# A change to a kernel

A Trainium2 kernel in raw Bass. Each change is traced through the code before it is run; then its result is given, and at the end why.

## The inputs

From the reference program:

~~~python
D_MODEL = 1024
BATCH = 1
SEQ = 512
DEPTH = 1
N_MIXERS = 2
N_META = 16
FOX_HEADS = 16
FOX_HEAD_DIM = D_MODEL // FOX_HEADS
FOX_Q_BLOCK = 128
HGRN_EXPAND = 128
HGRN_HEADS = D_MODEL // HGRN_EXPAND
HGRN_DK = HGRN_EXPAND
HGRN_DV = D_MODEL // HGRN_HEADS
HGRN_CHUNK = 64
FFN_HIDDEN = -(-8 * D_MODEL // (3 * 256)) * 256
N_FOX = (DEPTH + N_MIXERS - 1) // N_MIXERS
N_HGRN = DEPTH // N_MIXERS
EPS = 1e-6
CHUNK = 64
D_CONV = D_MODEL
CONV_K = 31
SSM_EXPAND = 2
D_INNER = SSM_EXPAND * D_MODEL
SSM_HEADDIM = 64
SSM_HEADS = D_INNER // SSM_HEADDIM
SSM_GROUPS = 4
SSM_HPG = SSM_HEADS // SSM_GROUPS
SSM_STATE = 128
SSM_CONV_K = 4
N_BRANCHES = 2
IN_GLU = 2 * D_CONV
IN_Z = D_INNER
IN_XBC = D_INNER + 2 * SSM_GROUPS * SSM_STATE
IN_DT = SSM_HEADS
IN_GATE = N_BRANCHES * D_MODEL
D_IN_PROJ = IN_GLU + IN_Z + IN_XBC + IN_DT + IN_GATE
MOE_GROUPS = 8
MOE_EXPERTS_PER_GROUP = 8
N_EXPERTS = MOE_GROUPS * MOE_EXPERTS_PER_GROUP
MOE_TOP_K = 2
D_FF_EXPERT = D_MODEL // 2
def setup_inputs(seed=0):
    out = dict(first_inputs(seed))
    for name, value in second_inputs(seed + 1).items():
        if name != "x":
            out[name + "_2"] = value
    return out
def setup_inputs(seed=0):
    import zlib
    import numpy as np
    out = dict(_drawn_inputs(seed))
    spreads = {}
    factors = {'attn_norm': 6.557,
     'ffn_norm': 3.544,
     'fox_q_norm': 8.0,
     'fox_k_norm': 8.0,
     'b_ada_2': 2.958,
     'norm1_g_2': 7.913,
     'cv_dw_b_2': 8.0,
     'cv_ln_g_2': 8.0,
     'cv_ln_b_2': 8.0,
     'ssm_conv_b_2': 8.0,
     'd_skip_2': 168.803,
     'ssm_norm_g_2': 8.0,
     'norm2_g_2': 6.317,
     'b_grp_2': 8.0,
     'b_er_2': 8.0,
     'final_g_2': 23.86}
    for name, (base, spread) in spreads.items():
        noise = np.random.default_rng([zlib.crc32(name.encode()), seed]).standard_normal(out[name].shape)
        drawn = base * np.exp(spread * noise) if base else spread * noise
        out[name] = jnp.asarray(drawn.astype(out[name].dtype))
    for name, factor in factors.items():
        out[name] = (out[name] * factor).astype(out[name].dtype)
    return out
~~~

## The kernel

This version passes the check below. Parts that the changes do not touch are left out, as marked.

~~~python
from collections import namedtuple
from contextlib import ExitStack
import numpy as np
import concourse.bass as bass
from concourse import mybir
F32 = mybir.dt.float32
U32 = mybir.dt.uint32
I32 = mybir.dt.int32
F32R = mybir.dt.float32r
ALU = mybir.AluOpType
ACT = mybir.ActivationFunctionType
AX = mybir.AxisListType.X
# ... lines 13 to 18 left out
NE = 64
# ... lines 20 to 24 left out
CONST_COLS = [("ident", 128), ("ones", 128), ("bones", 128), ("ustrict", 128), ("cmask", 128), ("smask", 128),
              ("iota8", 8), ("iota64", 64), ("tok", 4), ("eps", 1), ("sel4", 1), ("sel16", 16), ("half", 1), ("val", 8), ("one_eps", 2), ("eps2", 1), ("halves", 2)]
# ... lines 27 to 33 left out
        out[name] = (at, n)
        at += n
    return out, at
CO, CN = offsets(CONST_COLS)
PO, PN = offsets(PARAM_COLS)
NG = 6
HALVES = [(0, 12), (12, 10)]
SEGL = [(0, 512), (512, 16)]
SEGT = [(0, 512)]
DMA_SEMS = ["const", "in0", "in1", "in2", "in3", "param", "ol", "c_d", "nck0", "nck1", "w0", "w1", "xa0", "xa1", "xa2", "xb0", "xb1", "xb2",
            "spill", "sgs0", "sgs1", "yspill", "ysp0", "ysp1", "y01", "ymix", "sgb", "x2b", "rw", "n2d0", "n2d1", "scat",
            "xg0", "xg1", "yo0", "yo1", "g2", "g2b", "acs_d", "ab0", "ab1", "ab2", "out"]
SEMS = ["sq", "sq_used", "dg", "lo_p", "lo_d", "hn", "hnm", "hn_hi", "sc", "gr_hi", "gr_lo", "gr_used",
# ... lines 47 to 53 stand in the diff
SLOT_OF = (1, 0, 2)
Use = namedtuple("Use", "bank n full free ap")
Split = namedtuple("Split", "hi lo ready")
Gran = namedtuple("Gran", "load cols nk raw_at")
Load = namedtuple("Load", "parts slot value")
class Banks:
    def __init__(self, ps, full, free):
        self.ps, self.full, self.free = ps, full, free
        self.turn, self.count, self.uses = 0, [0] * 8, {}
    def take(self, *key, bank=None, skip=()):
        if bank is None:
            while self.turn % 8 in skip:
                self.turn += 1
# ... lines 67 to 75 left out
        self.engine, self.seen = engine, {}
    def wait_ge(self, sem, value):
        if self.seen.get(id(sem), 0) < value:
            self.seen[id(sem)] = value
            self.engine.wait_ge(sem, value)
class Count:
    def __init__(self, sem):
        self.sem, self.n = sem, 0
    def next(self):
        self.n += 1
        return self.sem
# ... lines 87 to 109 left out
    before, after = (sum(n for at, n in GATE_STEPS.items() if at < end) // 8 for end in (m, m + 1))
# ... lines 111 to 122 left out
def bank_table(ps):
# ... lines 124 to 146 left out
        for tt in range(4):
# ... lines 148 to 159 left out
    ps.before = list(ps.count)
# ... lines 161 to 169 left out
    ps.turn = 0
# ... lines 171 to 174 left out
    for half, (k0, nk) in enumerate(HALVES):
# ... lines 176 to 204 left out
    for tt in range(4):
# ... lines 206 to 270 left out
    for tt in range(4):
        t("lg", tt)
    held = {ps("lg", tt).bank for tt in range(4)}
    for nt in range(2, 8):
        t("mo", nt, skip=held)
        if nt in (5, 6):
            for tt in (0, 1) if nt == 5 else (2, 3):
                t("tok", tt, 0, skip=held)
    t("n2", skip=held)
    for tt in range(4):
        t("tok", tt, 1, skip=held)
    t("pos")
    t("list")
    t("rowl", bank=ps.turn % 8)
    t("ov")
    def gather(q):
        t("mx", q, 0)
        t("mx", q, 1)
# ... lines 289 to 298 stand in the diff
            t("mh", NE - 1)
        if n >= 2:
            t("my", n - 2)
    for tt in range(4):
        for half in range(2):
            t("sum", tt, half, bank=(4 + 2 * tt + half) % 8)
def weight_table(a, RG, RR, wf, wdt, sem):
    loads, grans, filled = [], [], [0, 0]
    def load(*parts):
        slot = len(loads) % 2
        ap = RG[:, slot * WC:(slot + 1) * WC]
        out = []
        for off, (nk, n), src in parts:
            out.append((ap[:, off:off + nk * n].rearrange("p (k n) -> p k n", k=nk), src))
        filled[slot] += 16 * (len(out) if loads else 2)
        loads.append(Load(out, sem[f"w{slot}"], filled[slot]))
# ... lines 315 to 321 left out
    def rows(w, c0):
        ap = load((0, (8, 512), wrows(w, 0, 8, c0, 512))).rearrange("p (k n) -> p k n", k=8)
        for j in range(4):
            grans.append((len(loads) - 1, ap[:, 2 * j:2 * j + 2, :]))
# ... lines 326 to 349 left out
    rows(fw, 2048)
    rows(fw, 2560)
# ... lines 352 to 372 left out
        for half in range(2):
# ... lines 374 to 418 left out
    for half, (k0, nk) in enumerate(HALVES):
# ... lines 420 to 446 left out
def build_program(nc, a):
    with ExitStack() as ctx:
        sem = {n: ctx.enter_context(nc.semaphore(n)) for n in DMA_SEMS + SEMS}
        osem = {n: ctx.enter_context(nc.semaphore("o_" + n)) for n in LOOP_SEMS}
        full = [ctx.enter_context(nc.semaphore(f"full{b}")) for b in range(8)]
        free = [ctx.enter_context(nc.semaphore(f"free{b}")) for b in range(8)]
        parts = {}
        for name, off, n in [(f"r{off}", off, n) for off, n in PARTS_AT] + [("ring_r", 32768 + 2 * WC, 2 * WC), *((f"expert{i}", 12288 + 3 * WC * i, 3 * WC) for i in range(3))]:
            with ExitStack() as under:
                if off:
                    under.enter_context(nc.sbuf_tensor("before_" + name, [128, off], F32))
                parts[name] = under.enter_context(nc.sbuf_tensor(name, [128, n], F32 if name.startswith("expert") else F32R))
        A = ctx.enter_context(nc.sbuf_tensor("arena", [128, 32768], F32))
# ... lines 460 to 462 left out
        SCR = ctx.enter_context(nc.sbuf_tensor("scr", [128, 1640], F32))
        CBM = ctx.enter_context(nc.sbuf_tensor("cbm", [128, 512], F32))
        ST = ctx.enter_context(nc.sbuf_tensor("stat", [128, 16], F32))
        PS = ctx.enter_context(nc.psum_tensor("ps", [128, 8, 512], F32))
        RR = parts["ring_r"]
        PSF = PS[:, :, :].rearrange("p a b -> p (a b)")
        ps = Banks(PS, full, free)
# ... lines 470 to 479 left out
        def view(off, *dims):
            v = A[:, off:off + int(np.prod(dims))]
            if len(dims) == 2:
                v = v.rearrange("p (a b) -> p a b", a=dims[0])
            return v
# ... lines 485 to 494 left out
        TMP = [SCR[:, 0:528], SCR[:, 528:1056]]
        RST = SCR[:, 1056:1584]
        ACC = RST
        MEAN = CBM[:, :]
        SC = SCR[:, 1584:1592]
        MOD = SCR[:, 1592:1640]
        ADAP = view(30080, 1, 512)[:, 0, :]
        hT = view(0, 8, L)
# ... lines 503 to 506 left out
        kT, v = view(8448, 8, L), view(13696, 4, D)
        vm = view(31184, 1, D)[:, 0, :]
        SEL8 = A[:, 32208:32336]
        qT = view(17792, 8, T)
        oH, oL = parts_at(8448, 8)[:, :, 0:T], parts_at(17792, 8)
        FL = view(23872, 4, L)[0:16]
        cT = FL[:, 0, :]
        NCK = [view(21888 + 1824 * i, 2, 912) for i in range(2)]
        PB = [(SCR, 0), (A, 1056), (A, 0)]
        PT = [view(12672, 2, 512), view(2112, 2, 512)]
        PF = [A[:, 25536 + 128 * i:25664 + 128 * i] for i in range(2)]
        PTM = A[:, 3136:3648]
        GB = [A[:, 3648:4160], A[:, 32240:32752], A[:, 30080:30592], SCR[:, 1056:1568]]
# ... lines 520 to 526 left out
        x2 = view(28672, 8, T)
        n1H, n1L = parts_at(0, 8), parts_at(4096, 8)
        UW = T + 30
        u_rows, cv = view(8192, 8, UW), view(12528, 8, T)
        cvH, cvL = parts_at(8192, 8), parts_at(12528, 8)
        ymix = view(28672, 8, T)
        Bf, Cf, Bt = view(18432, 4, T), view(20480, 4, T), view(22528, 4, 512)
        RAW = [A[:, at:at + 515] for at in (24576, 25092, 16640)] + [SCR[:, 0:515]]
        DT = view(25632, 4, T)[0:32]
        dtT, acsT = DT[:, 0, :], DT[:, 2, :]
        ALOG = P("alog", 0, 32)
        TK = view(27680, 5, 128)
        SGS = [A[:, 17408 + 512 * i:17920 + 512 * i] for i in range(2)]
        xsf, xdt, yT = view(8192, 4, T), view(10240, 4, 512), view(28672, 8, T)
# ... lines 541 to 544 left out
        MB = [view(12288, 2, 512), view(17408, 2, 512), view(26656, 2, 512)]
        CB2 = cols(CBM[:, :], 1).broadcast_to([128, 2, 512])
        ymix2, x2b, y01, SG = view(24576, 8, T), view(0, 8, T), view(8192, 8, T), view(20480, 8, T)
        yH, yL = [parts_at(12288, 8), parts_at(4096, 8)], [parts_at(8192, 8), parts_at(28672, 8)]
        mH, mL = parts_at(16384, 8), parts_at(24576, 8)
        RW = cols(SCR[:, 0:576], 8)
        RWG, RBC = view(9584, 8, 72), A[:, 10608:10680]
        SH2, SC2 = MOD[:, 24:32], SC
        LG = view(8768, 4, 72)
        gmax, gidx, emax, eidx, eg, el8 = (view(9088 + o, 4, 8) for o in (0, 32, 64, 96, 128, 200))
        s1, s2, gp, tmp1, tmp2 = (view(9248 + 4 * i, 4, 1) for i in (0, 1, 2, 5, 6))
        msel, OHS = view(9328, 4, 64), view(10096, 4, 64)
        msel_gx = msel.rearrange("p t (g x) -> p t g x", g=8)
        OH = [view(9584 + 256 * i, 4, 64) for i in range(2)]
        placed = cols(SCR[:, 1056:1312], 4)
        NB, INC, VV = (A[:, 10352 + 64 * i:10416 + 64 * i] for i in range(3))
        KEEP = CBM[:, 0:64]
        WK = [cols(KEEP[:, 4 * i:4 * i + 4], 4) for i in range(2)]
        SLOTU = CBM[:, 80:88].bitcast(U32)
        IDX, IDX2 = (cols(CBM[:, at:at + 32].bitcast(U32), 4) for at in (320, 352))
        TOKROW, YROW = CBM[:, 88:120].bitcast(U32), CBM[:, 256:320].bitcast(U32)
# ... lines 566 to 571 stand in the diff
        h2t = view(4096, 4, D)
        n2t = [A[:, 1024 * tt:1024 * tt + 1024] for tt in range(4)]
        XG = [A[:, 1024 * i:1024 * (i + 1)] for i in range(2)]
        XT = [view(2048 + 1024 * i, 8, 128) for i in range(2)]
        H13 = [A[:, 8192 + 512 * i:8192 + 512 * (i + 1)] for i in range(2)]
        YO = [A[:, 9216 + 512 * i:9216 + 512 * (i + 1)] for i in range(2)]
        HT = [view(10240 + 256 * i, 4, 64) for i in range(2)]
        SL = [view(10752 + 256 * i, 4, 64) for i in range(2)]
        OXG, OXT = XG[0][0:BLK, :], view(2048, 8, BLK)
        G2, FG = SCR[:, 0:512], A[:, 11264:12288]
        GATE0 = cols(SCR[:, 512:1024], 4)
        SS = KEEP[:, 16:20]
        Y = [[A[:, 12288 + 2048 * tt + 1024 * i:12288 + 2048 * tt + 1024 * (i + 1)] for i in range(2)] for tt in range(4)]
        OUT = [A[:, 20480 + 1024 * tt:20480 + 1024 * (tt + 1)] for tt in range(4)]
        def nck(p):
            return NCK[p % 2]
        def head_row(m, hh):
            x, at = PB[m % 3]
            n = 128 * (m % 4 + 1)
            return x[:, at + 512 - n:at + 528] if hh == 0 else x[:, at + 528:at + 544 + n]
# ... lines 592 to 610 left out
        def per_head(row, c, g):
            at = c * 32 + 8 * g
            return TK[:, row, at:at + 8].rearrange("p (h d) -> p h d", d=1).broadcast_to([128, 8, 64])
        def pick(n, h, m):
            return C("ident", 0, n)[:, h:h + 1].broadcast_to([n, m])
# ... lines 616 to 653 left out
        def expert_load(n, *whats):
            slot = SLOT_OF[n % 3]
            lo, hi = AT[whats[0]], AT[whats[-1]] + WC
            name = f"xa{slot}" if whats == ("w2",) else f"xb{slot}"
# ... lines 658 to 660 left out
            expert_loads.append((n, whats, EX[slot][:, lo:hi], a["wx"][n][:, lo:hi], sem[name]))
        first = [("w3", 0), ("w2", 2)]
        for what, n in (first[::-1] if len(loads) % 2 else first) + [("w1", 0), ("w3", 1), ("w2", 1), ("w1", 1), ("w2", 0), ("w1", 2), ("w3", 2)]:
            expert_load(n, what)
        for n in range(3, NE + 2):
            if n < NE - 1:
                expert_load(n, "w1", "w3")
            if n == NE - 2:
                expert_load(NE - 1, "w1", "w3")
# ... lines 670 to 680 left out
        XM = Split(mH, mL, lambda k: (sem["m_lo"], k + 1))
# ... lines 682 to 689 left out
        def pe(e):
# ... lines 691 to 697 left out
            def tile(out, X, use, k0=0, first=True, last=True, between={}):
                t, wh, wl = granule()
                nk = wh.shape[1]
                if first:
                    w.wait_ge(use.free, use.n)
                for k in range(nk):
# ... lines 704 to 706 left out
                    e.matmul(out, wh[:, k, :], X.hi[:, k0 + k, :], start=first and k == 0, stop=False)
# ... lines 708 to 713 left out
            def pair(uses, X, k0=0, first=True, last=True):
                gs = [granule() for _ in uses]
                nk = gs[0][1].shape[1]
                if first:
                    for use in uses:
                        w.wait_ge(use.free, use.n)
                for k in range(nk):
                    w.wait_ge(*X.ready(k0 + k))
                    for use, (_, wh, wl) in zip(uses, gs):
                        e.matmul(use.ap, wh[:, k, :], X.hi[:, k0 + k, :], start=first and k == 0, stop=False)
# ... lines 724 to 730 left out
            def fill(n, *key):
                u = ps(*key)
                w.wait_ge(u.free, u.n)
                filler(u.ap[0:64, 0:256], n)
# ... lines 735 to 771 left out
            def meta(u, ld, raw):
                w.wait_ge(loads[ld].slot, loads[ld].value)
# ... lines 774 to 779 left out
            def head_norm(stage, j):
                i = norm_at(stage, j)[0]
                if i is not None:
                    if (stage, j) == ("k", 7):
                        fill(3, "nm", i, 0)
# ... lines 785 to 790 left out
            fill(11, "x")
# ... lines 792 to 942 left out
            for half, (k0, nk) in enumerate(HALVES):
# ... lines 944 to 949 left out
                for c in range(4):
                    for j in range(2):
                        u = ps("fo", half, 2 * c + j)
                        for r in (0, 8):
                            tile(u.ap, XH[half], u, k0=r, first=r == 0, last=r == 8)
# ... lines 955 to 967 left out
            fill(2, *conv_tiles(0)[0])
# ... lines 969 to 1014 left out
            fill(4, "ln")
# ... lines 1016 to 1028 left out
            e.matmul(u.ap[:, 0:128], ident[:, 127:128].broadcast_to([128, 128]), TK[:, 1, :], start=True, stop=True).then_inc(u.full, 1)
# ... lines 1030 to 1121 left out
            for c in range(2):
                for r in (1, 0):
                    for j in range(4 if (c, r) == (0, 1) else 0, 4):
                        u = ps("so", 4 * c + j)
                        tile(u.ap, XY[r], u, first=r == 1, last=r == 0)
            def logits(k):
                w.wait_ge(sem["rwg"], 1)
# ... lines 1129 to 1136 left out
            def by_token(tt, half):
                u = ps("tok", tt, half)
# ... lines 1139 to 1143 left out
            for nt in range(8):
                whole("mo", nt, X=XM)
                if nt == 0:
# ... lines 1147 to 1149 left out
                    for k in range(8):
                        m = e.matmul(u.ap[:, 0:72], modcol(3, k).broadcast_to([128, 128]), RW[:, k, :], start=k == 0, stop=k == 7)
# ... lines 1152 to 1162 left out
            fill(6, "pos")
            u = ps("pos")
            w.wait_ge(sem["ohs"], 1)
            w.wait_ge(u.free, u.n)
            e.matmul(u.ap[:, 0:256], C("ustrict"), OHS.rearrange("p a b -> p (a b)"), start=True, stop=False)
            for k in range(3):
                m = e.matmul(u.ap[:, 64 * (k + 1):256], ones, OHS[:, k:k + 1, :].broadcast_to([128, 3 - k, 64]), start=False, stop=k == 2)
            m.then_inc(u.full, 1)
            u = ps("list")
            w.wait_ge(u.free, u.n)
            for k in range(4):
                e.matmul(u.ap[:, NE:2 * NE], ones, OHS[:, k, :], start=k == 0, stop=k == 3)
            fill(2, "rowl")
            def seated(u, j):
                for i in range(2):
                    w.wait_ge(sem["seat"], i + 1)
                    for tt in range(4):
                        for hh in range(2):
                            m = e.matmul(u.ap[64 * hh:64 * hh + 64, 0:NE], SEAT[:, i, tt, :], ASN[i][:, j, tt, :], start=i == 0 and tt == 0, stop=i == 1 and tt == 3)
                m.then_inc(u.full, 1)
            w.wait_ge(sem["asn"], 4)
            seated(u, 0)
# ... lines 1185 to 1194 stand in the diff
                    for j in range(4):
                        k = 4 * half + j
                        m = e.transpose(u.ap[:, j * 128:(j + 1) * 128], XG[i][:, k * 128:(k + 1) * 128], ident)
                    m.then_inc(u.full, 1)
            def hidden(ex):
                q, s = divmod(ex, 2)
                w1, s1_, n1_ = matrix("w1", ex)
                w3, s3_, n3_ = matrix("w3", ex)
                u = ps("mh", ex)
                w.wait_ge(u.free, u.n)
                w.wait_ge(s1_, n1_)
                for k in range(8):
                    if ex == NE - 1 and k == 4:
                        w.wait_ge(sem["sgb"], 32)
                    w.wait_ge(ps("mx", q, k // 4).free, ps("mx", q, k // 4).n + 1)
                    x = XT[q % 2][:, k, 64 * s:64 * s + 64]
                    e.matmul(u.ap[0:64], x, cols(w1, 8)[:, k, :], start=k == 0, stop=k == 7)
                    w.wait_ge(s3_, n3_)
                    m = e.matmul(u.ap[64:128], x, cols(w3, 8)[:, k, :], start=k == 0, stop=k == 7)
                m.then_inc(u.full, 1)
            def turn(ex):
                u, uh = ps("mt", ex), ps("mh", ex)
                w.wait_ge(uh.free, uh.n + 1)
                w.wait_ge(u.free, u.n)
                for j in range(4):
                    m = e.transpose(u.ap[:, j * 128:(j + 1) * 128], H13[ex % 2][:, j * 128:(j + 1) * 128], ident)
                m.then_inc(u.full, 1)
            def result(ex):
                w2, s2_, n2_ = matrix("w2", ex)
                u, ut = ps("my", ex), ps("mt", ex)
                w.wait_ge(s2_, n2_)
                w.wait_ge(ut.free, ut.n + 1)
                w.wait_ge(u.free, u.n)
                for k in range(4):
                    if ex == NE - 1:
                        w.wait_ge(sem[LAST_PARTS[k - 1]], 32) if k else w.wait_ge(s2_, n2_)
# ... lines 1231 to 1244 stand in the diff
                    w.wait_ge(u.free, u.n)
                    e.matmul(u.ap[0:1, 0:OVER], KEEP[:, 24:25], ident[:, 0:OVER], start=True, stop=True).then_inc(u.full, 1)
                if 1 <= n <= NE:
                    turn(n - 1)
                if n == NE - 2:
                    hidden(NE - 1)
                if n >= 2:
                    result(n - 2)
            def block(at, done):
                loop_wait(e, osem["gather"], done * 16)
                for k in range(8):
                    m = e.transpose(PS[:, 0, k * BLK:(k + 1) * BLK], OXG[:, k * 128:(k + 1) * 128], C("ident", 0, BLK)[:, 0:BLK])
# ... lines 1257 to 1273 left out
            def kept(tt):
                for half in range(2):
                    u, uh = ps("sum", tt, half), ps("tok", tt, half)
                    w.wait_ge(uh.free, uh.n + 1)
                    w.wait_ge(u.free, u.n)
                    e.matmul(u.ap, ident, h2t[:, tt, 512 * half:512 * half + 512], start=True, stop=False)
            def gated(tt):
                w.wait_ge(sem["wk"], 3)
# ... lines 1282 to 1292 left out
        def over_count(e):
            e.wait_ge(ps("ov").free, ps("ov").n + 1)
            e.wait_ge(sem["ovl"], 2)
# ... lines 1296 to 1306 left out
        def act(e):
            w = Once(e)
            t_next = [0]
            def split_to(last):
                while t_next[0] <= min(last, len(grans) - 1):
# ... lines 1312 to 1316 left out
                    else:
                        w.wait_ge(loads[ld].slot, 16 if t < 2 else loads[ld].value)
# ... lines 1319 to 1333 left out
            def root(u, name, nk, early=True):
                if name != "x":
                    w.wait_ge(sem["dg"], diags[name] - 1)
                if early:
                    e.activation(ST[:, 12:13], C("eps"), ACT.Sqrt)
                return evict(ST[:, 0:4], u, ACT.Sqrt, src=u.ap[:, 0:4], scale=1.0 / nk, bias=C("eps"))
# ... lines 1340 to 1367 left out
            e.activation(ST[:, 12:13], C("eps"), ACT.Sqrt)
# ... lines 1369 to 1379 left out
            evict(ST[0:NM, 4:5], u, ACT.Sqrt, src=u.ap[0:NM, 0:1], scale=1.0 / D, bias=C("eps", 0, NM))
# ... lines 1381 to 1384 left out
            e.activation(cols(SEL8, 8), cols(C("sel16"), 1).broadcast_to([128, 8, NM]), ACT.Copy).then_inc(sem["sc"], 1)
# ... lines 1386 to 1480 left out
            def squares_fin(k):
                square_after(ps("fo", 1, k), "fin", k, hT[:, k, NM:L])
                if k == 7:
                    e.activation(ST[:, 12:13], C("eps"), ACT.Sqrt)
# ... lines 1485 to 1505 left out
            e.activation(ST[:, 4:8], ST[:, 4:8], ACT.Sqrt, scale=1.0 / D, bias=C("eps2")).then_inc(ps("fin7").free, 1)
# ... lines 1507 to 1515 left out
            evict(ST[:, 8:12], u, ACT.Sqrt, src=u.ap[:, 0:4], scale=1.0 / D, bias=C("eps"))
# ... lines 1517 to 1676 left out
            def high_y(i):
                w.wait_ge(sem["yl"], 8 + i + 1)
                e.activation(yH[1][:, i, :], yT[:, i, :], ACT.Copy).then_inc(sem["y_hi"], 1)
# ... lines 1680 to 1701 left out
            for k in range(8):
                e.activation(yH[0][:, k, :], y01[:, k, :], ACT.Copy).then_inc(sem["y_hi"], 1)
            for c in range(2):
                for _ in range(8 if c else 5):
                    next_tile()
                for j in range(4):
                    nt = 4 * c + j
                    w.wait_ge(sem["mx"], nt + 1)
                    e.activation(mH[:, nt, :], ymix2[:, nt, :], ACT.Copy).then_inc(sem["m_hi"], 1)
            def by_token(tt, half):
                evict(h2t[:, tt, 512 * half:512 * half + 512], ps("tok", tt, half), ACT.Copy)
# ... lines 1713 to 1719 left out
            e.activation(ST[:, 12:13], C("eps"), ACT.Sqrt)
# ... lines 1721 to 1723 left out
            def row(tt, *halves):
                w.wait_ge(sem["nr"], 1)
                at = slice(512 * halves[0], 512 * halves[-1] + 512)
                for half in halves:
                    u = ps("tok", tt, half)
                    w.wait_ge(u.free, u.n + 1)
                return e.activation(n2t[tt][:, at], h2t[:, tt, at], ACT.Identity, scale=ST[:, tt:tt + 1])
            def kept(tt):
                w.wait_ge(sem["nrow"], tt + 1)
# ... lines 1733 to 1735 left out
            for tt in (0, 1):
                by_token(tt, 1)
                row(tt, 1).then_inc(sem["nrow"], 1)
# ... lines 1739 to 1741 left out
            for tt in (2, 3):
                row(tt, 0, 1).then_inc(sem["nrow"], 1)
                kept(tt)
            w.wait_ge(sem["rt_d"], 1)
            e.activation(eg, eg, ACT.Exp).then_inc(sem["rt_a"], 1)
            w.wait_ge(sem["rt_d"], 2)
            e.activation(eg, eg, ACT.Exp).then_inc(sem["rt_a"], 1)
# ... lines 1749 to 1755 left out
            for n in range(NE + 1):
                if n == 2:
                    w.wait_ge(sem["g2"], 16)
                    for i in range(2):
                        w.wait_ge(sem[f"n2d{i}"], 32)
                        at = 2 * D + 512 * i
                        e.dma_start(G2[64 * i:64 * i + 64, :], a["g2_d"][:, at:at + 512].broadcast_to([64, 512])).then_inc(sem["g2b"], 16)
                    e.dma_start(FG, a["final_g"].broadcast_to([128, D])).then_inc(sem["param"], 16)
                if n < NE:
# ... lines 1765 to 1777 left out
            e.activation(SS, C("tok"), ACT.Sqrt).then_inc(sem["fc_a"], 1)
# ... lines 1779 to 1791 left out
        def dve(e):
            w = Once(e)
            d = Count(sem["dve_c"])
            def last():
                w.wait_ge(d.sem, d.n)
# ... lines 1797 to 1801 left out
            def diagonal(r):
                return e.tensor_tensor(cols(RST[:, :T], 4), cols(ident, 1).broadcast_to([128, 4, 128]),
                                       r.rearrange("p (a b) -> p a b", b=1).broadcast_to([128, 4, 128]), ALU.mult).then_inc(sem["dg"], 1)
# ... lines 1805 to 1844 left out
            def ada(n):
                i, aw = ada_load[n]
                w.wait_ge(sem["sc"], 1)
                w.wait_ge(loads[i].slot, loads[i].value)
# ... lines 1849 to 1895 left out
            e.reciprocal(ST[:, 0:4], ST[:, 0:4]).then_inc(d.next(), 1)
            w.wait_ge(ps("xq").free, ps("xq").n + 1)
            e.reciprocal(ST[0:NM, 4:5], ST[0:NM, 4:5]).then_inc(d.next(), 1)
            last()
            diagonal(ST[:, 0:4])
            e.tensor_scalar(RST[0:NM, T:L], C("ident", 0, NM)[:, 0:NM], ST[0:NM, 4:5], None, ALU.mult).then_inc(sem["dg"], 1)
# ... lines 1902 to 1938 left out
            def forget_part(j):
# ... lines 1940 to 1945 left out
                if j == 7:
# ... lines 1947 to 1949 left out
                    e.tensor_tensor_scan(cT, C("ones", 0, 16)[:, 0:1].broadcast_to([16, L]), FL[:, 1, :], 0.0, ALU.mult, ALU.subtract).then_inc(sem["cscan"], 1)
# ... lines 1951 to 1968 left out
            for m in range(32 + 3):
# ... lines 1970 to 1994 left out
                if 1 <= m < 33:
# ... lines 1996 to 2001 left out
                    e.tensor_tensor(cols(PF[i % 2][:, at], 2), cols(prefix(m - 1), 2),
                                    SUM[:, 2 * m - 2:2 * m].rearrange("p (a b) -> p a b", b=1).broadcast_to([128, 2, NM]), ALU.mult).then_inc(sem["pfx"], 1)
# ... lines 2004 to 2033 left out
            e.reciprocal(ST[:, 0:4], ST[:, 0:4]).then_inc(d.next(), 1)
            last()
            diagonal(ST[:, 0:4])
# ... lines 2037 to 2080 left out
            e.tensor_copy(ST[:, 4:8], u.ap[:, 0:4]).then_inc(d.next(), 1)
            last()
            w.wait_ge(u7.full, u7.n + 1)
            e.tensor_tensor(ST[:, 4:8], ST[:, 4:8], u7.ap[:, 0:4], ALU.add).then_inc(u.free, 1)
            r = factors(u7, ub, ST[:, 4:8])
# ... lines 2086 to 2101 left out
            e.reciprocal(ST[:, 8:12], ST[:, 8:12]).then_inc(d.next(), 1)
# ... lines 2103 to 2186 left out
            r = factors(ps("ln"), ub, ST[:, 0:4])
# ... lines 2188 to 2247 left out
            def low_y(i):
                src, hi, lo = (yT, yH[1], yL[1]) if i < 8 else (y01, yH[0], yL[0])
                low("y", i, lo[:, i % 8, :], src[:, i % 8, :], hi[:, i % 8, :], sem["y_hi"], i + 1)
            def group_norm(g):
# ... lines 2252 to 2256 left out
                r = factors(ps("gn", g), ub, ST[:, 0:4])
# ... lines 2258 to 2266 left out
            def rows(g, j):
                short_conv(8 + 4 * g + j, [xsf[:, j, :], xsf[:, j + 1, :]], [xsf[:, j, :], xsf[:, j + 1, :]])
# ... lines 2269 to 2280 left out
            for g in range(4):
                u = ps("cb", g)
                w.wait_ge(u.full, u.n + 1)
                sm = cols(C("smask"), 1).broadcast_to([128, 4, 128])
# ... lines 2285 to 2306 left out
                if g < 3:
                    rows(g + 1, 0)
# ... lines 2309 to 2311 left out
                if g < 3:
                    rows(g + 1, 2)
            group_norm(3)
            w.wait_ge(sem["yl"], 16)
            diagonal(ST[:, 8:12])
            for i in (9, 11, 13, 15):
                low_y(i)
            for nt in range(8):
# ... lines 2320 to 2328 left out
                e.tensor_tensor(ymix2[:, nt, :], ymix2[:, nt, :], SG[:, nt, :], ALU.add).then_inc(sem["mx"], 1)
                w.wait_ge(sem["x2b"], 16)
                w.wait_ge(ps("rx").full, ps("rx").n + 1)
                e.tensor_tensor(x2b[:, nt, :], x2b[:, nt, :], ps("rx").ap, ALU.mult).then_inc(sem["x2r"], 1)
            w.wait_ge(sem["x2r"], 8)
# ... lines 2334 to 2339 left out
            e.tensor_tensor(RWG, RW, SC.rearrange("p (a b) -> p a b", b=1).broadcast_to([128, 8, 72]), ALU.mult).then_inc(sem["rwg"], 1)
# ... lines 2341 to 2355 left out
            bc = lambda x, n: x.broadcast_to([128, 4, n])
            u = ps("n2")
            w.wait_ge(u.free, u.n + 1)
            e.reciprocal(ST[:, 0:4], ST[:, 0:4]).then_inc(sem["nr"], 1)
            w.wait_ge(sem["nr"], 1)
            w.wait_ge(ps("cr").free, ps("cr").n + 1)
            for tt in range(4):
                u = ps("lg", tt)
                w.wait_ge(u.full, u.n + 1)
                e.scalar_tensor_tensor(LG[:, tt, :], u.ap[:, 0:72], ST[:, tt:tt + 1], RBC, ALU.mult, ALU.add).then_inc(u.free, 1)
# ... lines 2366 to 2375 left out
            e.tensor_tensor(eg, LG[:, :, 0:8], bc(gmax[:, :, 0:1], 8), ALU.subtract).then_inc(sem["rt_d"], 1)
            last()
            e.tensor_tensor(el8, cols(C("iota8"), 1).broadcast_to([128, 4, 8]), bc(gidx[:, :, 0:1], 8), ALU.is_equal).then_inc(d.next(), 1)
            last()
            e.tensor_tensor(msel_gx, LG[:, :, 8:72].rearrange("p t (g x) -> p t g x", g=8),
                            el8.rearrange("p t (g o) -> p t g o", o=1).broadcast_to([128, 4, 8, 8]), ALU.mult).then_inc(d.next(), 1)
# ... lines 2382 to 2388 left out
                e.max_index(IDX2[:, tt, :], emax[:, tt, :], el8[:, tt, :]).then_inc(d.next(), 1)
            e.tensor_scalar(gidx[:, :, 0:1], gidx[:, :, 0:1], 8.0, None, ALU.mult).then_inc(d.next(), 1)
            two_back()
            e.tensor_copy(eidx, IDX2).then_inc(d.next(), 1)
            last()
            e.tensor_tensor(eidx[:, :, 0:2], eidx[:, :, 0:2], bc(gidx[:, :, 0:1], 2), ALU.add).then_inc(d.next(), 1)
            last()
            i64 = cols(C("iota64"), 1).broadcast_to([128, 4, 64])
            for i in range(2):
                e.tensor_tensor(OH[i], i64, bc(eidx[:, :, i:i + 1], 64), ALU.is_equal).then_inc(d.next(), 1)
            last()
            e.tensor_tensor(OHS, OH[0], OH[1], ALU.add).then_inc(sem["ohs"], 1)
            for j, vals in enumerate((C("tok"), C("val"))):
# ... lines 2402 to 2407 stand in the diff
                e.tensor_tensor(placed if i else msel, OH[i], cols(u.ap[:, 0:256], 4), ALU.mult).then_inc(d.next(), 1)
            two_back()
            e.tensor_reduce(tmp1, msel, AX, ALU.add).then_inc(d.next(), 1)
            two_back()
            e.sem_inc(ps("pos").free, 1)
            e.tensor_reduce(tmp2, placed, AX, ALU.add).then_inc(d.next(), 1)
            places = C("iota64").rearrange("p (o b a) -> p o a b", o=1, b=4).broadcast_to([128, 4, 16, 4])
            for i, seat in enumerate((tmp1, tmp2)):
# ... lines 2416 to 2421 stand in the diff
                half = u.ap[64 * s:64 * s + 64, 0:NE].rearrange("p (q s) -> p s q", s=2)[:, s, :]
                e.tensor_scalar(TOKROW[64 * s:64 * s + 64, :], half, AWAY, None, ALU.add).then_inc(sem["list"], 1)
            e.tensor_copy(CNT, u.ap[:, NE:2 * NE]).then_inc(sem["list"], 1)
            w.wait_ge(sem["list"], 3)
            e.sem_inc(u.free, 1)
            u = ps("rowl")
            w.wait_ge(u.full, u.n + 1)
            e.tensor_scalar(YROW, u.ap[:, 0:NE], C("half"), AWAY, ALU.add, ALU.add).then_inc(u.free, 1)
            w.wait_ge(sem["rt_a"], 1)
            e.tensor_reduce(s1, eg, AX, ALU.add).then_inc(d.next(), 1)
            last()
            e.reciprocal(gp, s1).then_inc(d.next(), 1)
            e.tensor_tensor(eg, emax, bc(emax[:, :, 0:1], 8), ALU.subtract).then_inc(sem["rt_d"], 1)
            def overflow_list():
# ... lines 2436 to 2445 left out
                e.tensor_scalar(NB, INC, C("tok")[:, 0:1], None, ALU.is_le).then_inc(d.next(), 1)
                last()
                e.tensor_reduce(KEEP[:, 24:25], NB, AX, ALU.add).then_inc(sem["ovl"], 1)
                vb = cols(VV, 1).broadcast_to([128, 4, 64])
                for i, seat in enumerate((tmp1, tmp2)):
                    e.tensor_tensor(msel, OH[i], vb, ALU.mult).then_inc(d.next(), 1)
# ... lines 2452 to 2454 left out
                    e.tensor_tensor(s1, s1, seat, ALU.add).then_inc(d.next(), 1)
                    e.tensor_scalar(s2, seat, float(BLK), NONE, ALU.is_lt, ALU.mult).then_inc(d.next(), 1)
# ... lines 2457 to 2459 left out
                    e.tensor_copy(SLOTU[:, 4 * i:4 * i + 4].rearrange("p (a b) -> p a b", b=1), s1).then_inc(sem["slot"], 1)
                    w.wait_ge(sem["slot"], i + 1)
                e.tensor_scalar(VALU[:, 0, 0:4], C("tok"), 0.0, None, ALU.add).then_inc(sem["slot"], 1)
                e.tensor_scalar(VALU[:, 0, 4:8], C("tok"), 0.0, None, ALU.add).then_inc(sem["slot"], 1)
                e.tensor_scalar(VALU[:, 1, :], C("val"), -1.0, None, ALU.add).then_inc(sem["slot"], 1)
                e.tensor_scalar(VALU[:, 2, :], C("val"), 1023.0, None, ALU.add).then_inc(sem["slot"], 1)
                u = ps("ov")
                w.wait_ge(u.full, u.n + 1)
                e.tensor_copy(OVI[:, 0:OVER], u.ap[0:1, 0:OVER]).then_inc(u.free, 1)
                e.tensor_copy(OVI[:, OVER:OVER + 1], INC[0:1, 63:64]).then_inc(sem["ovl"], 1)
            def by_row(x, n):
                return x.rearrange("p (a b) -> p a b", b=1).broadcast_to([128, x.shape[1], n])
            def rows(q):
                i = q % 2
                if q >= 2:
                    u = ps("mh", 2 * q - 3)
                    w.wait_ge(u.full, u.n + 1)
                for half in range(2):
                    u = ps("mx", q, half)
                    w.wait_ge(u.full, u.n + 1)
                    for j in range(4):
                        k = 4 * half + j
                        m = e.tensor_scalar(XT[i][:, k, :], u.ap[:, 128 * j:128 * j + 128], SC2[:, k:k + 1], SH2[:, k:k + 1], ALU.mult, ALU.add)
                    m.then_inc(u.free, 1)
            rows(0)
            overflow_list()
            w.wait_ge(sem["rt_a"], 2)
            e.tensor_reduce(s1, eg, AX, ALU.add).then_inc(d.next(), 1)
            last()
            e.reciprocal(s1, s1).then_inc(d.next(), 1)
            last()
            e.tensor_tensor(eg, eg, bc(s1, 8), ALU.mult).then_inc(d.next(), 1)
            last()
            e.tensor_tensor(s2, eg[:, :, 0:1], eg[:, :, 1:2], ALU.add).then_inc(d.next(), 1)
            last()
            e.reciprocal(s2, s2).then_inc(d.next(), 1)
            last()
            e.tensor_tensor(s2, s2, gp, ALU.mult).then_inc(d.next(), 1)
            last()
            for i in range(2):
                e.tensor_tensor(WK[i], eg[:, :, i:i + 1], s2, ALU.mult).then_inc(sem["wk"], 1)
            w.wait_ge(sem["wk"], 2)
            e.tensor_tensor(GATE0, cols(ident, 1).broadcast_to([128, 4, 128]), WK[0].broadcast_to([128, 4, 128]), ALU.mult).then_inc(sem["wk"], 1)
# ... lines 2503 to 2513 left out
            for n in range(NE + 2):
                if n < NE and n % 2 == 0 and n + 2 < NE:
                    rows(n // 2 + 1)
                if 1 <= n <= NE:
# ... lines 2518 to 2520 left out
            def block(at, done):
                loop_wait(e, osem["xt"], done)
                e.tensor_tensor(OXT, cols(PS[:, 0, :], 8), by_row(SC2, BLK), ALU.mult).then_inc(osem["xtm"], 1)
                loop_wait(e, osem["xtm"], done)
                e.tensor_tensor(OXT, OXT, by_row(SH2, BLK), ALU.add).then_inc(osem["xtc"], 1)
# ... lines 2526 to 2530 left out
            def total(tt):
# ... lines 2532 to 2537 left out
                e.scalar_tensor_tensor(cols(y0, 2), cols(y1, 2), KEEP[:, 4 + tt:5 + tt], PS[:, b:b + 2, :], ALU.mult, ALU.add).then_inc(sem["fc_d"], 1)
# ... lines 2539 to 2549 left out
        def pool(e):
# ... lines 2551 to 2572 left out
            mask = cols(C("cmask"), 1).broadcast_to([128, 4, 128])
# ... lines 2574 to 2622 left out
            def low_y(*rows):
                for i in rows:
                    j, k = divmod(i, 8)
                    low(yL[1 - j][:, k, :], (yT, y01)[j][:, k, :], yH[1 - j][:, k, :], sem["y_hi"], i + 1, lows["y", i][0])
# ... lines 2627 to 2631 left out
            for c in range(2):
                tiles(8 if c else 5)
                for j in range(4):
                    nt = 4 * c + j
                    low(mL[:, nt, :], ymix2[:, nt, :], mH[:, nt, :], sem["m_hi"], nt + 1, sem["m_lo"])
            tiles(8)
            def rows(q):
                i = q % 2
                if q >= 2:
                    u = ps("mx", q - 2, 1)
                    w.wait_ge(u.full, u.n + 1)
                e.indirect_dma_start(XG[i], None, a["n2_d"], bass.IndirectOffsetOnAxis(ap=TOKROW[:, q:q + 1], axis=0),
                                     bounds_check=T - 1, oob_is_err=False).then_inc(sem[f"xg{i}"], 16)
            def results(ex):
                u = ps("my", ex)
                w.wait_ge(u.free, u.n + 1)
                w.wait_ge(ps("rowl").free, ps("rowl").n + 1)
                e.indirect_dma_start(a["y_d"], bass.IndirectOffsetOnAxis(ap=YROW[:, ex:ex + 1], axis=0), YO[ex % 2], None,
                                     bounds_check=4 * T - 1, oob_is_err=False).then_inc(sem[f"yo{ex % 2}"], 16)
            w.wait_ge(sem["list"], 2)
            w.wait_ge(sem["n2d0"], 32)
            w.wait_ge(sem["n2d1"], 32)
            for tt in range(4):
# ... lines 2655 to 2661 stand in the diff
                    rows(n // 2 + 2)
                if n == 3:
                    w.wait_ge(sem["ol"], 48)
                    w.wait_ge(sem["slot"], 6)
                if n >= 2:
                    results(n - 2)
                if 3 <= n < 27:
                    i, at = divmod(n - 3, 8)
                    e.indirect_dma_start(a[("tok_d", "row0_d", "row1_d")[i]], bass.IndirectOffsetOnAxis(ap=SLOTU[:, at:at + 1], axis=0), VALU[:, i, at:at + 1], None,
                                         bounds_check=OVER * BLK - 1, oob_is_err=False).then_inc(sem["scat"], 16)
            def block(at, done):
                loop_wait(e, osem["load"], done * 64)
                e.indirect_dma_start(OXG, None, a["n2_d"], bass.IndirectOffsetOnAxis(ap=LX, axis=0), bounds_check=T - 1, oob_is_err=False).then_inc(osem["gather"], 16)
# ... lines 2675 to 2677 left out
                e.sem_inc(osem["next"], 1)
            over_blocks(e, over_count(e), block)
        def sp(e):
            w = Once(e)
            pairs_after = dict(zip(ssd_load[1:] + [ssd_load[-1] + 1], ((0, 1, 2, 3), (4, 5), (6, 7), (8, 9), (10, 11), (12, 13), (14,), (15,))))
            def spread(p):
# ... lines 2684 to 2694 left out
                rows = a["acs_d"].rearrange("(o h) n -> o h n", o=1)
                e.dma_start(MB[p % 3], rows[:, 2 * p:2 * p + 2].broadcast_to([128, 2, T])).then_inc(done, 16)
                for hh in range(2):
                    e.dma_start(EB[p % 3][64 * hh:64 * hh + 64, :], a["acs_d"][2 * p + hh:2 * p + hh + 1].broadcast_to([64, T])).then_inc(done, 16)
            (dst, src), = loads[0].parts
            e.dma_start(dst[:, :, 0:256], src[:, :, 0:256]).then_inc(loads[0].slot, 16)
            for i in range(3):
                w.wait_ge(sem[f"in{i}"], 16)
            w.wait_ge(loads[0].slot, 16)
            e.dma_start(dst[:, :, 256:512], src[:, :, 256:512]).then_inc(loads[0].slot, 16)
            def nck_rows(p):
                for at, c0, n in ((0, 0, 400), (400, NM, T)):
                    src = a["c_d"].rearrange("(o h) n -> o h n", o=1)[:, 2 * p:2 * p + 2, c0:c0 + n].broadcast_to([128, 2, n])
                    e.dma_start(nck(p)[:, :, at:at + n], src).then_inc(sem[f"nck{p % 2}"], 16)
            for i, ld in enumerate(loads):
# ... lines 2710 to 2716 left out
                if any(i == at for at, _ in ada_load.values()):
                    w.wait_ge(loads[i - 1].slot, loads[i - 1].value)
                for dst, src in ld.parts if i else ():
                    e.dma_start(dst, src).then_inc(ld.slot, 16)
# ... lines 2721 to 2730 left out
                        if j >= 2:
                            w.wait_ge(sem["o_lo"], 5 + j)
                        e.dma_start(hT[:, 2 * j:2 * j + 2, :], a["xT"][:, 2 * j:2 * j + 2, :]).then_inc(sem[f"in{j}"], 16)
                for p in pairs_after.get(i, ()):
                    spread(p)
            for i, (ex, whats, dst, src, done) in enumerate(expert_loads):
                if i < 2:
                    for rs, value in released(len(loads) - 2 + i):
                        w.wait_ge(rs, value)
                elif i < 9:
                    u = ps("so" if i < 5 else "mo", 7)
                    w.wait_ge(u.full, u.n + 1)
# ... lines 2743 to 2749 stand in the diff
                if (whats, ex) == (("w1", "w3"), NE - 1):
                    for half in range(2):
                        at = slice(2048 * half, 2048 * half + 2048)
                        e.dma_start(cols(dst, 2)[:, :, at], cols(src, 2)[:, :, at]).then_inc(sem["sgb"] if half else done, 16)
                elif (whats, ex) == (("w2",), NE - 1):
                    for k in range(4):
                        e.dma_start(cols(dst, 4)[:, k, :], cols(src, 4)[:, k, :]).then_inc(sem[LAST_PARTS[k - 1]] if k else done, 16)
                else:
                    e.dma_start(dst, src).then_inc(done, 16)
            def block(at, done):
                loop_wait(e, osem["next"], done)
                ex = e.value_load(OVI[0:1, bass.ds(at, 1)], min_val=0, max_val=NE - 1)
# ... lines 2762 to 2766 left out
            for ex in (NE - 2, NE - 1):
                u = ps("my", ex)
                w.wait_ge(u.free, u.n + 1)
                w.wait_ge(sem[f"yo{ex % 2}"], 16 * NE // 2)
            e.sem_inc(osem["next"], 1)
            over_blocks(e, n, block)
            e.wait_ge(osem["next"], n + 1)
# ... lines 2774 to 2786 left out
def shape_constants():
# ... lines 2788 to 2800 left out
    put("tok", i[:, None] + 128 * np.arange(4)[None])
# ... lines 2802 to 2810 left out
def lay_params(x):
    p = np.zeros((128, PN), np.float32)
    def put(name, v, rows=128):
        at, n = PO[name]
        p[:rows, at:at + n] = v
# ... lines 2816 to 2836 left out
    put("rb", np.broadcast_to(np.concatenate([x["b_grp_2"][0], x["b_er_2"][0]])[None], (128, 72)))
# ... lines 2838 to 2840 left out
def arrays(x):
    xt = np.concatenate([x["meta_tokens"], x["x"][0]], axis=0)
    return {
# ... lines 2844 to 2849 left out
        "w_mix_out": x["w_mix_out_2"][0], "wx": np.concatenate([np.asarray(x[name][0]).reshape(NE, k, 128, WC // k).transpose(0, 2, 1, 3).reshape(NE, 128, WC) for name, k in (("w2_2", 4), ("w1_2", 8), ("w3_2", 8))], axis=2),
# ... lines 2851 to 2868 left out
~~~

## The check

Each version is built for the chip and then run in the instruction-level simulator with its race detector on. The run must end, and the outputs must be finite and agree with the reference within bounds. A version can fail by a data race, a semaphore race, a deadlock, NaN or inf, wrong values, a read of memory that it has not written, or a refusal by the build. The simulator fills memory that was never written with NaN and refuses most reads of bytes that still belong to an earlier tile.

## Change 1, to the kernel above

~~~diff
--- before.py
+++ after.py
@@ -47,7 +47,7 @@
         "nsq", "nrm", "pfx", "lp_d", "lp_a", "cscan", "nckm", "qk", "sdone", "pmax", "pexp", "prec", "pnorm", "pv", "o_hi", "o_lo",
         "adv", "gs", "hx", "hid_hi", "hid_lo", "x2", "n1", "n1_hi", "uzero", "cv", "xbc", "bc", "alog", "acs",
         "tk_d", "tk2", "cvc", "cvn", "cv_s", "cv_hi", "xs", "cb", "mrel", "mexp", "mm", "xd", "yg", "yl",
-        "y_hi", "mx", "x2r", "m_hi", "m_lo", "rwg", "nr", "nrow", "rt_d", "rt_a", "wk", "ohs", "ovl", "slot", "list", "asn", "seat",
+        "y_hi", "mx", "x2r", "m_hi", "m_lo", "rwg", "nr", "nrow", "rt_d", "rt_a", "wk", "ohs", "ovl", "first", "slot", "list", "asn", "seat",
         "xt", "sl", "ht", "fc_a", "fc_d", "res", "dve_c"]
 LOOP_SEMS = ["load", "gather", "xt", "xtm", "xtc", "h", "hc", "ht", "silu", "mul", "y", "yc", "store", "next", "end", "pad"]
 LAST_PARTS = ["ymix", "x2b", "y01"]
@@ -289,10 +289,12 @@
     gather(0)
     for n in range(NE + 2):
         if n < NE:
-            if n % 2 == 0 and n + 2 < NE:
+            if n % 2 == 0 and 0 < n < NE - 2:
                 gather(n // 2 + 1)
             if n < NE - 1:
                 t("mh", n)
+            if n == 1:
+                gather(1)
         if 1 <= n <= NE:
             t("mt", n - 1)
         if n == NE - 2:
@@ -566,6 +568,8 @@
         OVI = CBM[0:1, 124:141].bitcast(I32)
         LX, LY = CBM[0:BLK, 142:143].bitcast(U32), CBM[:, 143:144].bitcast(U32)
         VALU = cols(CBM[:, 144:168].bitcast(U32), 3)
+        CHOSEN = [KEEP[:, 28 + 8 * i:36 + 8 * i].rearrange("p (t s o) -> p t s o", t=4, s=2) for i in range(2)]
+        FIRST = [SCR[:, 512 * i:512 * i + 512].rearrange("p (t s x) -> p t s x", t=4, s=2) for i in range(2)]
         SEAT = A[:, 10752:11264].rearrange("p (i t j) -> p i t j", i=2, t=4)
         ASN = [A[:, 11264 + 512 * i:11776 + 512 * i].rearrange("p (w t x) -> p w t x", w=2, t=4) for i in range(2)]
         CNT = CBM[:, 188:252]
@@ -1185,10 +1189,22 @@
             u = ps("rowl")
             w.wait_ge(u.free, u.n)
             seated(u, 1)
-            fill(6, "mx", 0, 0)
+            fill(1, "mx", 0, 0)
+            def first_rows_of_pair():
+                w.wait_ge(sem["first"], 1)
+                for half in range(2):
+                    u = ps("mx", 0, half)
+                    w.wait_ge(u.free, u.n)
+                    for j in range(4):
+                        k = 4 * half + j
+                        for tt in range(4):
+                            w.wait_ge(ps("tok", tt, half).free, ps("tok", tt, half).n + 1)
+                            m = e.matmul(u.ap[:, j * 128:(j + 1) * 128], h2t[:, tt, 128 * k:128 * k + 128],
+                                         FIRST[0][:, tt].rearrange("p s x -> p (s x)"), start=tt == 0, stop=tt == 3)
+                    m.then_inc(u.full, 1)
             def rows(q):
                 i = q % 2
-                w.wait_ge(sem[f"xg{i}"], 16 * (q // 2 + 1))
+                w.wait_ge(sem[f"xg{i}"], 16 * ((q + 1) // 2))
                 for half in range(2):
                     u = ps("mx", q, half)
                     w.wait_ge(u.free, u.n)
@@ -1231,14 +1247,16 @@
                     for hh in range(2):
                         m = e.matmul(u.ap[64 * hh:64 * hh + 64], HT[ex % 2][:, k, :], cols(w2, 4)[:, k, 512 * hh:512 * hh + 512], start=k == 0, stop=k == 3)
                 m.then_inc(u.full, 1)
-            rows(0)
+            first_rows_of_pair()
             for n in range(NE + 2):
                 if n == 0:
                     hidden(0)
-                if n % 2 == 0 and n + 2 < NE:
+                if n % 2 == 0 and 0 < n < NE - 2:
                     rows(n // 2 + 1)
                 if 0 < n < NE - 1:
                     hidden(n)
+                if n == 1:
+                    rows(1)
                 if n == 0:
                     u = ps("ov")
                     w.wait_ge(sem["ovl"], 1)
@@ -2402,6 +2420,9 @@
                 for i in range(2):
                     val = vals[:, 4 * i * j:4 * i * j + 4].rearrange("p (a b) -> p a b", b=1)
                     e.scalar_tensor_tensor(ASN[i][:, j], bc(val, 64), -AWAY, OH[i], ALU.add, ALU.mult).then_inc(sem["asn"], 1)
+            for i in range(2):
+                e.tensor_tensor(CHOSEN[i], OH[i][:, :, 0:2].rearrange("p t (s o) -> p t s o", o=1),
+                                ST[:, 0:4].rearrange("p (t s o) -> p t s o", s=1, o=1).broadcast_to([128, 4, 2, 1]), ALU.mult).then_inc(d.next(), 1)
             u = ps("pos")
             w.wait_ge(u.full, u.n + 1)
             for i in range(2):
@@ -2416,6 +2437,12 @@
                 two_back() if i == 0 else last()
                 e.tensor_tensor(SEAT[:, i].rearrange("p t (a b) -> p t a b", b=4), places,
                                 seat.rearrange("p t (a b) -> p t a b", b=1).broadcast_to([128, 4, 16, 4]), ALU.is_equal).then_inc(sem["seat"], 1)
+            for i in range(2):
+                w.wait_ge(sem["seat"], i + 1)
+                e.tensor_tensor(FIRST[i], SEAT[:, i].rearrange("p t (o x) -> p t o x", o=1).broadcast_to([128, 4, 2, 64]),
+                                CHOSEN[i].broadcast_to([128, 4, 2, 64]), ALU.mult).then_inc(d.next(), 1)
+            last()
+            e.tensor_tensor(FIRST[0], FIRST[0], FIRST[1], ALU.add).then_inc(sem["first"], 1)
             u = ps("list")
             w.wait_ge(u.full, u.n + 1)
             for s in range(2):
@@ -2655,7 +2682,6 @@
                 for half in range(2):
                     u = ps("tok", tt, half)
                     w.wait_ge(u.full, u.n + 1)
-            rows(0)
             rows(1)
             for n in range(NE + 2):
                 if n % 2 == 0 and n + 4 < NE:
@@ -2743,7 +2769,7 @@
                     if i == 3:
                         w.wait_ge(sem["m_hi"], 8)
                     if i == 7:
-                        w.wait_ge(sem["xg0"], 16)
+                        w.wait_ge(sem["list"], 2)
                 else:
                     u = ps("my" if "w2" in whats else "mh", ex - 3)
                     w.wait_ge(u.full, u.n + 1)
~~~

### Trace

1. The diff, hunk by hunk.
 - SEMS gains "first".
 - Bank table: gather(1) moves from trip 0 to trip 1, after mh 1.
 - CHOSEN is new on KEEP columns 28..43; FIRST is new on SCR 0..511 and 512..1023.
 - PE: filler count 6 becomes 1. `first_rows_of_pair` builds mx 0 by matmul from h2t and FIRST[0]. The xg wait becomes `16 * ((q + 1) // 2)`.
 - PE loop: `rows(0)` goes, and `rows(1)` moves behind `hidden(1)`.
 - DVE: two CHOSEN products, two FIRST products and a sum that increments "first".
 - Pool: `rows(0)`, the gather into XG[0], goes.
 - SP: load 7 waits for list 2 instead of xg0 16.

2. Shapes. CHOSEN is 4·2·1 = 8 columns per i, so KEEP 28..35 and 36..43. Printed KEEP users are WK at 0..7, SS at 16..19 and column 24, so nothing printed overlaps. FIRST[i] is 4·2·64 = 512 columns. The ST operand [128,4,1,1] broadcasts to [128,4,2,1]. All operands are SBUF fp32, starting at partition 0.

3. Does the product equal the old gather and transpose? `OH[i][:, :, 0:2]` selects experts 0 and 1, and ST[:, 0:4] holds the reciprocal root that `row` uses as its scale. SEAT column x is the same index that `seated` uses as the output row of TOKROW, so the `places` permutation is shared. The output column s·64+x matches `XT[...][:, k, 64 * s:64 * s + 64]`. An unfilled seat gives zero, where the gather left old bytes; its result row carries an index pushed out of bounds. Values agree.

4. Accumulation. Each j runs tt 0..3 with start at tt 0 and finishes before j+1 begins. The Trainium skill's PSUM page says a `first_mm` clears bits over the whole bank but not data, so finished columns stay. The eight groups are never interleaved within a bank, and this closes.

5. DVE hazards. OH is complete through the `last()` before OHS. CHOSEN increments dve_c, and the `last()` in the second seat trip covers both halves. FIRST[i] waits for seat i+1, and a `last()` precedes the sum. Added d counts come before msel and placed, so the relative reach of the later `two_back()` is unchanged.

6. SCR reuse. Could FIRST overwrite RW (SCR 0..575) under a reader? RWG is DVE's own earlier read, and DVE waits `ps("cr").free` + 1, behind the PE read of RW. G2 is loaded over FIRST[0] by ACT at trip 2; GATE0 lands on FIRST[1] after DVE's `rows(0)`, which needs mx 0, hence "first". ACT's trips 0 and 1 are partly left out, but their silu work follows mh, which follows these matmuls on PE. SL over SEAT follows mh in the same way.

7. Semaphore counts. xg1 gets its first 16 from q=1, and (1+1)//2 = 1. xg0 gets its first from q=2, and 3//2 = 1. At q=3 the wait is 32 and at q=4 it is 32 on xg0, matching two gathers each. At the last pair, q=31, the wait is 256 on xg1: 16 odd gathers. The counts hold. "list" 2 at load 7 follows the two TOKROW writes on one engine; loads from index 5 already sit behind `mo` 7 full, so the ring's reads are finished.

8. Deadlock and banks. With pos in bank p, list is p+1, rowl and ov p+2, mx 0 p+3 and p+4, mh 0 p+5, mh 1 p+6, mx 1 p+7 and p, mt 0 p+1, then mx 2 p+2 and p+3. PE order is mx 0, mh 0, ov, mh 1, mx 1, mt 0, mx 2. Each bank's uses occur in table order. DVE sits in `rows(1)` until PE has run `hidden(1)`, which needs only XT[0], weights and a free bank. `overflow_list` needs ov, which PE issues after `hidden(0)`. No cycle appears.

9. What waits left with the removed gather? Pool's preamble has `w.wait_ge(sem["n2d0"], 32)` and `w.wait_ge(sem["n2d1"], 32)` before `rows(0)`. Formerly XT[0] was written after n2d → gather → xg0 → PE transpose → mx 0 full. These n2d counts track the stores of n2t into n2_d, the table the gathers read.

10. Where does XT[0] lie? `view(2048 + 1024 * i, 8, 128)` puts XT[0] at A 2048..3071. `n2t[2]` is A[:, 2048:3072]: the same bytes. DVE's `rows(0)` writes `XT[i][:, k, :]` after only `ps("mx", 0, half).full`.

11. Does the new chain cover the store of n2t[2]? `first_rows_of_pair` waits for "first", the bank's free, and `ps("tok", tt, half).free` + 1. That last says ACT has evacuated h2t; it says nothing about the store out of n2t[2]. "first" descends from seat, pos and ohs, which are DVE and PE work on LG. The rt_a wait on DVE follows ACT's `row` and `kept` for tt 2 and 3 in ACT's program order, but a DMA is still reading after it is issued. The DMA page gives the completion semaphore as the ordering a kernel author has. No printed DVE or PE line before `rows(0)` waits for n2d0. The body of `kept` and parts of the routing code are left out.

12. Is XT[1], over n2t[3], exposed as well? Its `rows(1)` still comes through xg1, whose gather is behind Pool's n2d waits. XG[0] over n2t[0] is written by Pool's q=2 gather, also behind them. Only XT[0] lost its order.

13. Weighing. Values, counts, banks and spaces hold. The fault is that DVE writes A 2048..3071 while the DMA storing n2t[2] may still be reading it, with no semaphore path between them. Even where the store usually ends sooner, a race detector would report the unordered pair. The remaining chance rests on an unseen n2d wait on DVE or PE. The forecast is a data race.

Verdict before the run: it fails with a data race (chance of passing: 17 in 100).

### Result

The version failed with a data race.

~~~text
RaceCondition: Single-core race (core 0)
WRITE(arena) without proper synchronization with prior op READ(arena) that updates n2d0 to 32, but this WRITE only waited on n2d0 >= 0. The prior op is SDMA packets on HWDGE queue of Activation (qActDynamicHW) engines 0,1,2,3,4,5,6,7,8,9,10,11,12,13,14,15 (#27 on engine 0).
Prior Instruction I-12106 : ACT DMACopy wait:S[nrow]>=3 out=[dt.float32@n2_d_set+262144:[[1024, 128], [1, 1024]]] in=[dt.float32@arena_set+2048:[[32768, 128], [1, 1024]]] queue=qActDynamicHW mode=Copy oob_is_err=True cce_op=AluOpType.bypass single_packet=False ant_dge_precooked=True  update:S[n2d0]+=16
Current Instruction I-15237 : DVE TensorScalarPtr wait:S[full0]>=47 out=[dt.float32@arena_set+2048:[[32768, 128], [1, 128]]] in=[dt.float32@ps_set:[[4096, 128], [1, 128]], dt.float32@scr_set+1584:[[1640, 128], [1, 1]], dt.float32@scr_set+1616:[[1640, 128], [1, 1]]] op0=AluOpType.mult reverse0=False op1=AluOpType.add reverse1=False apply_transpose=False is_tensor_scalar_addr=False is_scalar_tensor_tensor=False is_tensor_tensor_scan=False negate_second_output=False 
~~~

## Trying a fix

Step 11 found this: I-15237, the first DVE write to XT[0], waits only for full0 at 47, while I-12106 may still read arena 2048. DVE must wait for n2d0 at 32 before `rows(0)`; `rows(1)` already stands behind xg1 and Pool's n2d waits.

~~~diff
--- before.py
+++ after.py
@@ -2509,4 +2509,5 @@
                         m = e.tensor_scalar(XT[i][:, k, :], u.ap[:, 128 * j:128 * j + 128], SC2[:, k:k + 1], SH2[:, k:k + 1], ALU.mult, ALU.add)
                     m.then_inc(u.free, 1)
+            w.wait_ge(sem["n2d0"], 32)
             rows(0)
             overflow_list()
~~~

At 32 both stores counted on n2d0 have landed, so the read of n2t[2] is over before XT[0] is written. ACT issues those stores without needing anything from DVE's `rows(0)`, so no cycle is likely. No count or space changes. The remaining risk is a second fault behind this one, such as an unseen user of KEEP 28..43 or an unseen reader that the removed gather used to order. Chance of passing: 88 in 100.

The patched version passed the check.

The pass confirms that the unordered write to XT[0] is gone and that no second fault showed; it was not run on a chip. The patch cures the fault. It keeps the first gather removed, but every DVE line from `rows(0)` on again stands behind the two stores counted on `n2d0`. "DVE must wait" is too strong: a wait on PE in `first_rows_of_pair`, ahead of mx 0 full, would carry the same order. That ACT's stores need nothing from `rows(0)` rests partly on the left-out body of `kept`.

## Why change 1 failed

An engine's write into bytes that a DMA may still read needs a path from that DMA's completion; the need is in the message and in the overlapping views. Before the change, Pool's waits ahead of the gather carried that path through to DVE.

A chip is exposed too: the DMA page of the Trainium skill gives the completion semaphore as the ordering available. Rows stored wrong would be gathered later. The long routing chain makes an actual overlap a matter of timing (not run).

The trace in hindsight. The forecast was right, and steps 9 to 11 decided it.

Recounted, these hold: `16 * ((q + 1) // 2)` gives 16, 16, 32, 32 and 256 for q = 1, 2, 3, 4 and 31; no other printed line uses KEEP 28..43 by that name, though `MEAN` and `CB2` view the same bytes of `CBM` and their uses are left out; the banks run as step 8 lists them.

Step 11 left open whether an unseen line waits for `n2d0`; the message's `n2d0 >= 0` settles that for this write. Step 6's ACT order in trips 0 and 1 rested partly on left-out lines, and the pass of the patched version fits it in the simulator only. Step 12's claim that XT[1] stays ordered agrees with the patched version, which adds no wait to `rows(1)`.

Step 5 is false where it says that the added d counts come before msel and placed: that holds for the two CHOSEN counts only. The two FIRST counts come after both, and the `last()` before the sum waits for them, so no printed `two_back()` changes its reach.

To carry over. When a change removes an instruction that later work was ordered behind, such as a DMA gather, list the waits that stood before it, and check each later access that leaned on them for another order. For an engine's write into bytes that an earlier store may still read, that order is a path from the store's completion, such as a wait on its semaphore.
